# A change to a kernel

A Trainium2 kernel in raw Bass. Each change is traced through the code before it is run; then its result is given, and at the end why.

## The inputs

From the reference program:

~~~python
D_MODEL = 1024
BATCH = 1
SEQ = 512
DEPTH = 1
DEC_BATCH = 1
DEC_SEQ = 512
PAST_LEN = 128
GRID_W = 64
N_MIXERS = 3
EPS = 1e-6
NA_HEADS = 16
NA_HEAD_DIM = D_MODEL // NA_HEADS
NA_MAX_KH = 8
NA_KW = 16
POOL_WINDOWS = (2, 4, 8, 16)
POOL_GROUPS = 4
POOL_GROUP_DIM = D_MODEL // POOL_GROUPS
GLA_HEADS = 4
GLA_DK = D_MODEL // 2
GLA_DV = D_MODEL
GLA_HEAD_K = GLA_DK // GLA_HEADS
GLA_HEAD_V = GLA_DV // GLA_HEADS
GLA_GATE_RANK = 16
GLA_GATE_TAU = 16.0
GLA_CHUNK = 64
GLA_IN_WIDTH = 2 * GLA_DK + 2 * GLA_DV + 2 * GLA_GATE_RANK
N_EXPERTS = 16
EC_CAPACITY = 2
D_EXPERT = 2048
kernel_name = 'hybrid_bidir_encoder_na_pool_gla_ec'
_drawn_inputs = setup_inputs
def setup_inputs(seed: int = 0) -> dict:
    key = jax.random.key(seed)
    ks = jax.random.split(key, 24)
    n_a, n_b, n_c = _mixer_counts()
    nrm = jax.random.normal
    f32 = jnp.float32
    return {
        'x_prompt': nrm(ks[0], (BATCH, SEQ, D_MODEL), f32),
        'x_sample': nrm(ks[1], (DEC_BATCH, DEC_SEQ, D_MODEL), f32),
        'norm_mix_g': 1.0 + 0.02 * nrm(ks[2], (DEPTH, D_MODEL), f32),
        'norm_ffn_g': 1.0 + 0.02 * nrm(ks[3], (DEPTH, D_MODEL), f32),
        'final_norm_g': 1.0 + 0.02 * nrm(ks[4], (D_MODEL,), f32),
        'na_w_qkv': nrm(ks[5], (n_a, D_MODEL, 3 * D_MODEL), f32) * D_MODEL ** -0.5,
        'na_rpb': 0.02 * nrm(ks[6], (n_a, NA_HEADS, 2 * NA_MAX_KH - 1, 2 * NA_KW - 1), f32),
        'na_w_o': nrm(ks[7], (n_a, D_MODEL, D_MODEL), f32) * D_MODEL ** -0.5,
        'pool_w': nrm(ks[8], (n_b, POOL_GROUPS, POOL_GROUP_DIM, POOL_GROUP_DIM), f32) * POOL_GROUP_DIM ** -0.5,
        'pool_scale': 1.0 + 0.02 * nrm(ks[9], (n_b, D_MODEL), f32),
        'gla_w_in': nrm(ks[10], (n_c, D_MODEL, GLA_IN_WIDTH), f32) * D_MODEL ** -0.5,
        'gla_w_gate_f': nrm(ks[11], (n_c, GLA_GATE_RANK, GLA_DK), f32) * GLA_GATE_RANK ** -0.5,
        'gla_b_gate_f': 0.1 * nrm(ks[12], (n_c, GLA_DK), f32),
        'gla_w_gate_b': nrm(ks[13], (n_c, GLA_GATE_RANK, GLA_DK), f32) * GLA_GATE_RANK ** -0.5,
        'gla_b_gate_b': 0.1 * nrm(ks[14], (n_c, GLA_DK), f32),
        'gla_norm_g': 1.0 + 0.02 * nrm(ks[15], (n_c, GLA_DV), f32),
        'gla_w_o': nrm(ks[16], (n_c, GLA_DV, D_MODEL), f32) * GLA_DV ** -0.5,
        'router_w': nrm(ks[17], (DEPTH, D_MODEL, N_EXPERTS), f32) * D_MODEL ** -0.5,
        'moe_w_gate': nrm(ks[18], (DEPTH, N_EXPERTS, D_MODEL, D_EXPERT), f32) * D_MODEL ** -0.5,
        'moe_w_up': nrm(ks[19], (DEPTH, N_EXPERTS, D_MODEL, D_EXPERT), f32) * D_MODEL ** -0.5,
        'moe_w_down': nrm(ks[20], (DEPTH, N_EXPERTS, D_EXPERT, D_MODEL), f32) * D_EXPERT ** -0.5,
    }
def setup_inputs(seed=0):
    import zlib
    import numpy as np
    out = dict(_drawn_inputs(seed))
    spreads = {}
    factors = {'norm_mix_g': 5.91, 'norm_ffn_g': 3.479, 'final_norm_g': 2.87, 'na_rpb': 7.863}
    for name, (base, spread) in spreads.items():
        noise = np.random.default_rng([zlib.crc32(name.encode()), seed]).standard_normal(out[name].shape)
        drawn = base * np.exp(spread * noise) if base else spread * noise
        out[name] = __import__('jax').numpy.asarray(drawn.astype(out[name].dtype))
    for name, factor in factors.items():
        out[name] = (out[name] * factor).astype(out[name].dtype)
    return out
~~~

## The kernel

This version passes the check below. Parts that the changes do not touch are left out, as marked.

~~~python
import numpy as np
import concourse.bass as bass
from concourse import mybir
from contextlib import ExitStack
F32 = mybir.dt.float32
F32R = mybir.dt.float32r
U32 = mybir.dt.uint32
ALU = mybir.AluOpType
ACT = mybir.ActivationFunctionType
AX = mybir.AxisListType
P = 128
D = 1024
T = 512
TRUNKS = 2
GRID_W = 64
ROWS = T // GRID_W
KW = 16
KH = 8
HEADS = 16
HD = D // HEADS
E = 16
CAP = 2 * T // E
F = 2048
EPS = 1e-6
MASKED = -1e30
KC = D // P
TILES = T // P
QCOLS = GRID_W // TILES
WIN = 2 * P
WIN_COL = [min(max(QCOLS * i - KW // 2, 0), GRID_W - WIN // ROWS) for i in range(TILES)]
KIND = [0, 1, 1, 2]
PAIRED = 2
HALF_TILES = TILES // 2
GROUP = 4
GROUPS = HEADS // GROUP
GC = GROUP * HD
RAW_SLOTS = 8
SLOTS = 4
PAIR = 2048
HALF = F // 2
BANK = 512
LINE = 512
FRONT_Q = TRUNKS * GROUPS
GU_PAIRS = 8
D_PAIRS = 4
OUT_JOBS = [(f"w{n}", b) for n, b in enumerate((5, 0, 1, 5, 0, 1, 5, 0))]
QK_JOBS = [("q0", 5), ("k0", 0), ("q1", 1), ("k1", 5)]
STAGES = {
    "pre": QK_JOBS,
    "first": [("v0", 0), ("v1", 1), *QK_JOBS],
    "inner": [("v0", 0), ("v1", 1), *OUT_JOBS, *QK_JOBS],
    "last": [("v0", 0), ("v1", 1), *OUT_JOBS, *[(f"o{n}", b) for n, b in enumerate((1, 5, 0, 1, 5, 0, 1, 0))]],
}
PAIRS = [("q", 0), ("k", 0), ("v", 0), ("q", 1), ("k", 1), ("v", 1), ("w", 0), ("q", 2), ("k", 2), ("v", 2), ("w", 1),
         ("q", 3), ("k", 3), ("v", 3), ("w", 2), ("w", 3)]
SLOT = {"pre": dict(q=0, k=1), "first": dict(v=2, q=3, k=0), "inner": dict(v=1, w=2, q=3, k=0), "last": dict(v=1, w=2, o=3)}
FRONT_PAIRS = TRUNKS * len(PAIRS)
ROUTER_BANKS = (2, 6)
NORM_BANKS = (2, 3, 6, 7)
K_BANK = 5
def stage_name(g):
    return {0: "first", GROUPS - 1: "last"}.get(g, "inner") if isinstance(g, int) else "inner"
def jobs_before(b, g, bank):
    pre, first, inner, last = (sum(k == bank for _, k in STAGES[n]) for n in ("pre", "first", "inner", "last"))
    at = b * (pre + first + (GROUPS - 2) * inner + last)
    if g is None:
        return at
    return at + pre + {"first": 0, "inner": first + (g - 1) * inner, "last": first + (GROUPS - 2) * inner}[stage_name(g)]
def turn(b, g, job):
    jobs = STAGES["pre" if g is None else stage_name(g)]
    at = [n for n, _ in jobs].index(job)
    bank = jobs[at][1]
    return bank, jobs_before(b, g, bank) + sum(k == bank for _, k in jobs[:at])
AHEAD = 3
FIN_POOL = (2, 3)
FIN_SQUARE = 6
FIN_VECTOR = tuple(t for t in range(TRUNKS * TILES) if t not in FIN_POOL)
HT_AFTER = 6
def encoder_kernel(nc, x, g_mix, g_ffn_col, g_ffn, g_fin, w_qkv, bias, w_o, router_w, w_gate, w_up, w_down, identity, y):
    h_dram = nc.dram_tensor("h_rows", [TRUNKS * T, D], F32).ap()
    u_dram = nc.dram_tensor("u_rows", [TRUNKS * T, D], F32).ap()
    wqkv_v = w_qkv.rearrange("(k p) n -> p k n", p=P)
    wo_v = w_o.rearrange("(k p) n -> p k n", p=P)
    with ExitStack() as ctx:
        def sb(name, shape, dt=F32):
            return ctx.enter_context(nc.sbuf_tensor(name, shape, dt))
        def sem(name):
            return ctx.enter_context(nc.semaphore(name))
        ident = sb("ident", [P, P])
# ... lines 90 to 94 left out
        ssq = sb("ssq", [P, 28])
        var = sb("var", [P, 28])
        sdev = sb("sdev", [P, 28])
        rstd = sb("rstd", [P, 28])
        newt = sb("newt", [P, 3, 28])
# ... lines 100 to 111 left out
        def sb_line(name, shape, dt=F32):
            return ctx.enter_context(nc.sbuf_tensor(name, shape, dt, align_bytes=LINE))
        with ExitStack() as front:
            ut_high = front.enter_context(nc.sbuf_tensor("ut_high", [P, KC * T], F32R, align_bytes=LINE))
            ut_rest = front.enter_context(nc.sbuf_tensor("ut_rest", [P, KC * T], F32R, align_bytes=LINE))
# ... lines 117 to 127 left out
        with ExitStack() as attention:
            v_off = attention.enter_context(nc.sbuf_tensor("v_off", [P, TILES - 1, GC], F32, align_bytes=LINE))
            bias_sb = attention.enter_context(nc.sbuf_tensor("bias_sb", [P, 2, 3, WIN], F32, align_bytes=LINE))
            ot_high = attention.enter_context(nc.sbuf_tensor("ot_high", [P, 2, T], F32R, align_bytes=LINE))
            ot_rest = attention.enter_context(nc.sbuf_tensor("ot_rest", [P, 2, T], F32R, align_bytes=LINE))
        h_more = sb_line("h_more", [P, TILES, D])
        early_t = early[:, :].rearrange("p (i d) -> p i d", i=TILES)
# ... lines 135 to 150 left out
        ps = ctx.enter_context(nc.psum_tensor("ps", [P, 8 * BANK], F32))
        def bank(b, n=1):
            return ps[:, b * BANK:(b + n) * BANK]
# ... lines 154 to 156 left out
        xe_in = [[sem(f"xe_in{b}{i}") for i in range(TILES)] for b in range(TRUNKS)]
# ... lines 158 to 173 left out
        ssq_xa, ssq_xd = sem("ssq_xa"), sem("ssq_xd")
        ssq_f = sem("ssq_f")
        rstd_x = sem("rstd_x")
# ... lines 177 to 179 left out
        var_done = sem("var_done")
        sdev_done = sem("sdev_done")
        norm_step = sem("norm_step")
        xe_done = sem("xe_done")
        scaled = sem("scaled")
        xs_done = sem("xs_done")
        xt_front = sem("xt_front")
        uth_done = sem("uth_done")
        utr_done = sem("utr_done")
# ... lines 189 to 225 left out
        def body_q(e, i):
            return FRONT_Q + GU_PAIRS // SLOTS + (2 * (GU_PAIRS + D_PAIRS) // SLOTS) * e + i // SLOTS
        def body_turn(e, i):
            return GU_PAIRS // RAW_SLOTS + (2 * (GU_PAIRS + D_PAIRS) // RAW_SLOTS) * e + i // RAW_SLOTS
        def pairs_before(e):
            return SLOTS * (body_q(e, 0) - FRONT_Q)
        def wait_full(eng, b, g, job):
            bank, before = turn(b, g, job)
            eng.wait_ge(full[bank], before + 1)
            return bank
        def wait_copied(eng, b, g, job):
            bank, before = turn(b, g, job)
            eng.wait_ge(free[bank], before + 1)
        ot_last = [ut_high[:, n * 2 * T:(n + 1) * 2 * T].rearrange("p (f t) -> p f t", f=2) for n in range(2)]
        def ot_of(g):
            return ot_last if stage_name(g) == "last" else (ot_high, ot_rest)
        def head_count(b, g):
            return HEADS * b + GROUP * g
        @block.sync
        def _(sp):
            def load(q, j, src):
                if not (isinstance(q, int) and q == 0):
                    sp.wait_ge(rest_done, SLOTS * (q - 1) + j + 1)
                sp.dma_start(raw[:, j, :].rearrange("p (k n) -> p k n", k=src.shape[1]), src).then_inc(raw_in[j], 16)
            def gate_up_rows(e, h, jj):
                rows_ = (w_gate, w_up)[jj % 2][bass.ds(e * D + (jj // 2) * 2 * P, 2 * P), h * HALF:(h + 1) * HALF]
                return rows_.rearrange("(k p) n -> p k n", p=P)
            def down_rows(e, h, jj):
                return w_down[bass.ds(e * F + h * HALF + jj * 2 * P, 2 * P), :].rearrange("(k p) n -> p k n", p=P)
            def load_pair(e, i, src):
                sp.wait_ge(rest_done, SLOTS * (body_q(e, i) - RAW_SLOTS // SLOTS) + i % SLOTS + 1)
                r = i % RAW_SLOTS
                sp.dma_start(raws[r].rearrange("p (k n) -> p k n", k=src.shape[1]), src).then_inc(raw_in[r], 16)
            def load_first(i):
                if i < SLOTS:
                    return load(FRONT_Q, i, gate_up_rows(0, 0, i))
                if i < SLOTS + 2:
                    sp.wait_ge(voff_in, 32 * TRUNKS * GROUPS)
                elif i == SLOTS + 2:
                    sp.wait_ge(s_mm, HEADS * TRUNKS)
                else:
                    sp.wait_ge(max_done, TILES * HEADS * TRUNKS)
                src = gate_up_rows(0, 0, i)
                sp.dma_start(raws[i].rearrange("p (k n) -> p k n", k=src.shape[1]), src).then_inc(raw_in[i], 16)
            def load_nth(n):
                if n >= FRONT_PAIRS:
                    return load_first(n - FRONT_PAIRS)
                what, g = PAIRS[n % len(PAIRS)]
                if what == "w":
                    src = wo_v[:, 2 * g:2 * g + 2, :]
                else:
                    c = "qkv".index(what) * D + g * GC
                    src = wqkv_v[:, :, c:c + GC]
                load(n // SLOTS, n % SLOTS, src)
            def load_bias(b, g, p):
                if g == GROUPS:
                    b, g = b + 1, 0
                if b >= TRUNKS:
                    return
                if b or g:
                    sp.wait_ge(max_done, TILES * (head_count(b, g) - GROUP + PAIRED * (p + 1)))
                if p and g == 0:
                    sp.wait_ge(xt_front, KC * (b + 1))
                h = GROUP * g + PAIRED * p
                sp.dma_start(bias_of[p].rearrange("p a c k -> p a (c k)"),
                             bias[h * P:(h + PAIRED) * P, :].rearrange("(a p) k -> p a k", p=P)).then_inc(bias_in[p], 16)
            for i in range(TILES):
                sp.dma_start(early_t[:, i, :], x[i * P:(i + 1) * P, :]).then_inc(xe_in[0][i], 16)
            sp.dma_start(ident[:, :], identity).then_inc(const_in, 16)
            sp.dma_start(g_col[:, :], g_mix).then_inc(const_in, 16)
            for n in range(SLOTS):
# ... lines 297 to 321 left out
            def load_run(e, i, rows_of, of, h, count):
                for jj in range(count):
                    load_pair(e, i + jj, rows_of(of, h, jj))
# ... lines 325 to 333 left out
                sp.wait_ge(fin_done, n + 1)
                sp.dma_start(y[t * P:(t + 1) * P, :], h_rows[t // TILES][:, t % TILES, :]).then_inc(y_out, 16)
            sp.wait_ge(y_out, 16 * len(FIN_VECTOR))
        @block.gpsimd
        def _(pool):
            def load_grow(g):
                pool.dma_start(grow[:, :], g.broadcast_to([P, D])).then_inc(grow_in, 16)
            def rows_of(buf, dram, b, lo=0, hi=TILES):
                return buf[:, lo:hi, :], dram[b * T + lo * P:b * T + hi * P, :].rearrange("(i p) d -> p i d", p=P)
            pool.wait_ge(xe_in[0][TILES - 1], 16)
            pool.dma_start(*rows_of(xh, x, 0)).then_inc(xh_in, 16)
            load_grow(g_ffn)
            for b in range(TRUNKS):
                if b:
                    pool.wait_ge(u_out, 32 * b)
                    pool.wait_ge(h_out, 16 * b)
                    pool.dma_start(*rows_of(xh, x, b)).then_inc(xh_in, 16)
                if b + 1 < TRUNKS:
                    pool.wait_ge(s_mm, HEADS * (b + 1))
                    for i in range(TILES):
                        if i == 2:
                            pool.wait_ge(max_done, TILES * HEADS * (b + 1))
                        pool.dma_start(early_t[:, i, :], x[(b + 1) * T + i * P:(b + 1) * T + (i + 1) * P, :]).then_inc(xe_in[b + 1][i], 16)
                for k in full:
                    pool.wait_ge(free[k], jobs_before(b + 1, None, k))
# ... lines 359 to 361 left out
                for i in range(TILES):
                    pool.wait_ge(scaled, TILES * b + i + 1)
                    nc.gpsimd.tensor_tensor(arena[:, i, :], arena[:, i, :], grow[:, :], ALU.mult).then_inc(xs_done, 1)
                    if i % 2:
                        pool.wait_ge(xs_done, TILES * b + i + 1)
# ... lines 367 to 369 left out
            def gather(e):
                pool.indirect_dma_start(xg, None, u_dram, bass.IndirectOffsetOnAxis(ap=rows[:, e:e + 1], axis=0)).then_inc(gathered, 16)
# ... lines 372 to 376 left out
            for e in range(E - 1):
# ... lines 378 to 384 left out
                pool.indirect_dma_start(h_dram, bass.IndirectOffsetOnAxis(ap=rows[:, e:e + 1], axis=0), ys, None,
                                        compute_op=ALU.add).then_inc(scattered, 16)
            pool.wait_ge(scattered, 16 * (E - 1))
            last_rows = bass.IndirectOffsetOnAxis(ap=rows[:, E - 1:E], axis=0)
# ... lines 389 to 393 left out
            for n, t in enumerate(FIN_POOL):
                pool.wait_ge(fin_scaled, n + 1)
                row = h_rows[t // TILES][:, t % TILES, :]
                nc.gpsimd.tensor_tensor(row, row, grow[:, :], ALU.mult).then_inc(fin_pool, 1)
                pool.wait_ge(fin_pool, n + 1)
                pool.dma_start(y[t * P:(t + 1) * P, :], row).then_inc(y_pool, 16)
# ... lines 400 to 402 left out
            pool.indirect_dma_start(y, last_rows, last_h, None).then_inc(y_pool, 16)
            pool.wait_ge(y_pool, 16 * (len(FIN_POOL) + 1))
        @block.scalar
        def _(act):
            def high(q, j):
                act.wait_ge(raw_in[j], 16 * (q + 1))
                nc.scalar.copy(w_high[:, j, :], raw[:, j, :]).then_inc(high_done, 1)
            def square(c, src, i, junk, done):
                nc.scalar.activation(junk, src[:, i, :], ACT.Square, accum_out=ssq[:, TILES * c + i:TILES * c + i + 1]).then_inc(done, 1)
            def root(c):
                act.wait_ge(var_done, c + 1)
                cols = slice(TILES * c, TILES * (c + 1) if c < 3 * TRUNKS else TILES * c + 1)
                nc.scalar.activation(sdev[:, cols], var[:, cols], ACT.Sqrt).then_inc(sdev_done, 1)
            def exponentials(A, hh):
                act.wait_ge(nmx_done, A + hh + 1)
                for i in range(TILES):
                    nc.scalar.activation(scores[hh % 2][:, i, :], scores[hh % 2][:, i, :], ACT.Exp, bias=nmx[:, hh % 2, i:i + 1],
                                         accum_out=psum_row[:, hh % 2, i:i + 1]).then_inc(exp_done, 1)
            def copy_pt(A, hh):
                act.wait_ge(pt_mm, A + hh + 1)
                nc.scalar.copy(pt[:, 512:1024], bank(3)).then_inc(pt_act, 1)
            def copy_v(b, g, part):
                k = wait_full(act, b, g, f"v{part}")
                nc.scalar.copy(v[:, 2 * part:2 * part + 2, :].rearrange("p i n -> p (i n)"), bank(k)).then_inc(free[k], 1)
            def shift_v(b, g):
                wait_copied(act, b, g, "v0")
                wait_copied(act, b, g, "v1")
                act.dma_start(v_off[0:HD, :, :], v[HD:P, 0:TILES - 1, :]).then_inc(voff_in, 16)
                act.dma_start(v_off[HD:P, :, :], v[0:HD, 1:TILES, :]).then_inc(voff_in, 16)
            def copy_q(b, g, m):
                k = wait_full(act, b, g, f"q{m}")
                nc.scalar.mul(qt[:, m, :], bank(k), HD ** -0.5).then_inc(free[k], 1)
            def split_ot(A, g, p):
                act.wait_ge(pv_mm, A + PAIRED * (p + 1))
                nc.scalar.copy(ot_of(g)[0][:, p, :], bank(4)).then_inc(oth_done, 1)
            def next_high(b, g, what, last_job, q):
                wait_full(act, b, g, last_job)
                high(q, SLOT["pre" if g is None else stage_name(g)][what])
            def x_squares(b, i):
                act.wait_ge(xe_in[b][i], 16)
                if i:
                    act.wait_ge(ssq_xa, 2 * b + 1)
                square(b, early_t, i, arena[:, 0, :], ssq_xa)
            def split_x(b):
                for kc in range(KC):
                    act.wait_ge(xt_front, KC * b + kc + 1)
                    nc.scalar.activation(ut_high[:, kc * T:(kc + 1) * T], bank(NORM_BANKS[kc % 4]), ACT.Copy,
                                         scale=g_col[:, kc:kc + 1]).then_inc(uth_done, 1)
            def before_groups(b):
                copy_q(b, None, 0)
                copy_q(b, None, 1)
                next_high(b, None, "q", "q1", SLOTS * b + 1)
            def h_squares(b, i):
                wait_copied(act, b, GROUPS - 1, f"o{2 * i}")
                wait_copied(act, b, GROUPS - 1, f"o{2 * i + 1}")
                if i:
                    act.wait_ge(ssq_h, TILES * b + i)
                square(TRUNKS + b, xh, i, squares_junk, ssq_h)
            def copy_h(b, i):
                act.wait_ge(rt_mm, 2 * (TILES * b + i) + 1)
                nc.scalar.copy(rt[i % 2][:, 0:BANK], bank(ROUTER_BANKS[i % 2])).then_inc(rt_act, 1)
            def scale_h(b):
                act.wait_ge(rstd_done, b + 1)
                act.wait_ge(rt_used, TILES * (b + 1))
                for i in range(TILES):
                    at = TILES * (TRUNKS + b) + i
                    nc.scalar.activation(arena[:, i, :], xh[:, i, :], ACT.Copy, scale=rstd[:, at:at + 1]).then_inc(scaled, 1)
            def exp_logits(b):
                act.wait_ge(lg_step, 3 * (b + 1))
                nc.scalar.activation(lg[:, :, :], lg[:, :, :], ACT.Exp).then_inc(lexp_done, 1)
            def group(b, g):
                A = head_count(b, g)
# ... lines 475 to 509 left out
                    exponentials(A, 2)
                    copy_pt(A, 1)
                    exponentials(A, 3)
                    split_ot(A, g, 0)
                    copy_pt(A, 2)
                    copy_pt(A, 3)
                    next_high(b, g, "w", "w7", at)
                    split_ot(A, g, 1)
            act.sem_inc(ys_done, 1)
            for i in (0, 2):
                x_squares(0, i)
            root(0)
            high(0, 0)
            act.wait_ge(const_in, 16 * 2)
            split_x(0)
            for j in range(1, SLOTS):
                high(0, j)
            before_groups(0)
            for b in range(TRUNKS):
                group(b, 0)
                with act.Fori(1, GROUPS - 1) as g:
# ... lines 531 to 553 left out
            def step_silu(s, used_by_gate_up):
                act.wait_ge(pair_used, used_by_gate_up)
                nc.scalar.activation(silu, bank(0, 2), ACT.Silu).then_inc(silu_done, 1)
            def rows_high(e):
                act.wait_ge(xt_mm, e + 1)
                nc.scalar.copy(xt_high[:, :], bank(6, 2)).then_inc(xth_done, 1)
            def hidden_high(s):
                act.wait_ge(ht_mm, s + 1)
                nc.scalar.copy(ht_high[:, :], bank(6, 2)).then_inc(hth_done, 1)
            def result(e, used_by_down):
                act.wait_ge(pair_used, used_by_down)
                act.wait_ge(ys_free, e + 1)
                nc.scalar.activation(ys, bank(4, 2), ACT.Copy, scale=gate_w[:, bass.ds(e, 1)]).then_inc(ys_done, 1)
            def highs(e, lo, hi):
                for i in range(lo, hi):
                    q, before = (FRONT_Q + i // SLOTS, 0) if e is None else (body_q(e, i), body_turn(e, i))
                    act.wait_ge(pair_used, SLOTS * (q - FRONT_Q - 1) + i % SLOTS + 1)
                    act.wait_ge(raw_in[i % RAW_SLOTS], 16 * ((FRONT_Q if i % RAW_SLOTS < SLOTS else 0) + before + 1))
                    nc.scalar.copy(w_high[:, i % SLOTS, :], raws[i % RAW_SLOTS]).then_inc(high_done, 1)
            rows_high(0)
# ... lines 574 to 592 left out
            def h_square(t):
                c, i = t // TILES, t % TILES
                n = t - (t > FIN_SQUARE)
                act.wait_ge(h_in[c], 16)
                if n >= 2:
                    act.wait_ge(ssq_f, n - 1)
                square(4 + c, h_rows[c], i, (xg, ys)[n % 2], ssq_f)
            def scale(n, t):
                c, i = t // TILES, t % TILES
                act.wait_ge(rstd_f, c + 1)
                nc.scalar.activation(h_rows[c][:, i, :], h_rows[c][:, i, :], ACT.Copy,
                                     scale=rstd[:, TILES * (4 + c) + i:TILES * (4 + c) + i + 1]).then_inc(fin_scaled, 1)
            highs(E - 1, 12, 13)
            h_square(0)
# ... lines 607 to 621 left out
            act.wait_ge(h_done, 1)
            act.wait_ge(ssq_f, TRUNKS * TILES - 1)
            nc.scalar.activation(xg, last_h, ACT.Square, accum_out=ssq[:, 24:25]).then_inc(ssq_l, 1)
            root(6)
        @block.vector
        def _(dve):
            def rest(q, j, r=None):
                dve.wait_ge(high_done, SLOTS * q + j + 1)
                nc.vector.tensor_tensor(w_rest[:, j, :], raws[j if r is None else r], w_high[:, j, :].bitcast(F32), ALU.subtract).then_inc(rest_done, 1)
            def one_over_rms(c):
                cols = slice(TILES * c, TILES * (c + 1) if c < 3 * TRUNKS else TILES * c + 1)
                if c < TRUNKS:
                    dve.wait_ge(ssq_xa, 2 * (c + 1))
                    dve.wait_ge(ssq_xd, 2 * (c + 1))
                elif c < 2 * TRUNKS:
                    dve.wait_ge(ssq_h, TILES * (c % TRUNKS + 1))
                elif c < 3 * TRUNKS:
                    dve.wait_ge(ssq_f, TILES * (c % TRUNKS + 1) - (c % TRUNKS))
                    if c % TRUNKS:
                        dve.wait_ge(ssq_fd, 1)
                else:
                    dve.wait_ge(ssq_l, 1)
                nc.vector.tensor_scalar(var[:, cols], ssq[:, cols], 1.0 / D, EPS, ALU.mult, ALU.add).then_inc(var_done, 1)
                dve.wait_ge(sdev_done, c + 1)
                n = 4 * c
                nc.vector.reciprocal(newt[:, 0, cols], sdev[:, cols]).then_inc(norm_step, 1)
                dve.wait_ge(norm_step, n + 1)
                nc.vector.tensor_tensor(newt[:, 1, cols], newt[:, 0, cols], newt[:, 0, cols], ALU.mult).then_inc(norm_step, 1)
                dve.wait_ge(norm_step, n + 2)
                nc.vector.tensor_tensor(newt[:, 2, cols], newt[:, 1, cols], var[:, cols], ALU.mult).then_inc(norm_step, 1)
                dve.wait_ge(norm_step, n + 3)
                nc.vector.tensor_scalar(newt[:, 1, cols], newt[:, 2, cols], -0.5, 1.5, ALU.mult, ALU.add).then_inc(norm_step, 1)
                dve.wait_ge(norm_step, n + 4)
                done = (rstd_x, rstd_done, rstd_f, rstd_l)[c // TRUNKS]
                nc.vector.tensor_tensor(rstd[:, cols], newt[:, 0, cols], newt[:, 1, cols], ALU.mult).then_inc(done, 1)
                dve.wait_ge(done, c % TRUNKS + 1)
            def normalise(c, dst, src, i, done):
                nc.vector.scalar_tensor_tensor(out=dst[:, i, :], in0=src[:, i, :], scalar=rstd[:, TILES * c + i:TILES * c + i + 1],
                                               in1=grow[:, :], op0=ALU.mult, op1=ALU.mult).then_inc(done, 1)
            def biased(A, b, g, hh):
                p, half = hh // 2, hh % 2
                dve.wait_ge(s_mm, A + hh + 1)
                dve.wait_ge(bias_in[p], 16 * (GROUPS * b + g + 1))
                nc.vector.memset(nmx[:, hh % 2, :], 0.0)
                for i in range(TILES):
                    a, tile = i // HALF_TILES, HALF_TILES * half + i % HALF_TILES
                    nc.vector.tensor_tensor_reduce(out=scores[hh % 2][:, i, :], in0=ps[:, 6 * BANK + i * WIN:6 * BANK + (i + 1) * WIN],
                                                   in1=bias_of[p][:, a, KIND[tile], :], scale=1.0, scalar=-3e38, op0=ALU.add,
                                                   op1=ALU.max, accum_out=mx[:, hh % 2, i:i + 1]).then_inc(max_done, 1)
                dve.wait_ge(max_done, TILES * (A + hh + 1))
                nc.vector.tensor_scalar(nmx[:, hh % 2, :], mx[:, hh % 2, :], -1.0, None, ALU.mult).then_inc(nmx_done, 1)
            def copy_pt(A, hh):
                dve.wait_ge(pt_mm, A + hh + 1)
                nc.vector.tensor_copy(pt[:, 0:512], bank(2)).then_inc(pt_dve, 1)
            def normalise_rows(A, hh):
                s = hh % 2
                dve.wait_ge(exp_done, TILES * (A + hh + 1))
                nc.vector.reciprocal(rinv[:, s, :], psum_row[:, s, :]).then_inc(rinv_done, 1)
                dve.wait_ge(rinv_done, A + hh + 1)
                for i in range(TILES):
                    nc.vector.tensor_scalar(scores[s][:, i, :], scores[s][:, i, :], rinv[:, s, i:i + 1], None, ALU.mult).then_inc(norm_done, 1)
            def copy_k(b, g, m):
                k = wait_full(dve, b, g, f"k{m}")
                nc.vector.tensor_copy(kt[:, m, :], bank(k)).then_inc(free[k], 1)
            def split_ot(b, g, p):
                dve.wait_ge(oth_done, 2 * (GROUPS * b + g) + p + 1)
                high, low = ot_of(g)
                nc.vector.tensor_tensor(low[:, p, :], bank(4), high[:, p, :].bitcast(F32), ALU.subtract).then_inc(ot_done, 1)
            def add_out(b, g, what, lo, hi):
                for n in range(lo, hi):
                    k = wait_full(dve, b, g, f"{what}{n}")
                    part = xh[:, n // 2, (n % 2) * BANK:(n % 2 + 1) * BANK]
                    nc.vector.tensor_tensor(part, bank(k), part, ALU.add).then_inc(free[k], 1)
            def x_squares(b, i):
                dve.wait_ge(xe_in[b][i], 16)
                if i > 1:
                    dve.wait_ge(ssq_xd, 2 * b + 1)
                at = TILES * b + i
                nc.vector.tensor_tensor_reduce(out=arena[:, 2, :], in0=early_t[:, i, :], in1=early_t[:, i, :], scale=1.0,
                                               scalar=0.0, op0=ALU.mult, op1=ALU.add, accum_out=ssq[:, at:at + 1]).then_inc(ssq_xd, 1)
            def x_scale(b):
                for i in range(TILES):
                    nc.vector.tensor_scalar(early_t[:, i, :], early_t[:, i, :], rstd[:, TILES * b + i:TILES * b + i + 1], None,
                                            ALU.mult).then_inc(xe_done, 1)
            def copy_h(b, i):
                dve.wait_ge(rt_mm, 2 * (TILES * b + i) + 2)
                nc.vector.tensor_copy(rt[i % 2][:, BANK:2 * BANK], bank(ROUTER_BANKS[i % 2] + 1)).then_inc(rt_dve, 1)
            def split_x(b):
                for kc in range(KC):
                    dve.wait_ge(uth_done, KC * b + kc + 1)
                    nc.vector.scalar_tensor_tensor(out=ut_rest[:, kc * T:(kc + 1) * T], in0=bank(NORM_BANKS[kc % 4]),
                                                   scalar=g_col[:, kc:kc + 1], in1=ut_high[:, kc * T:(kc + 1) * T].bitcast(F32),
                                                   op0=ALU.mult, op1=ALU.subtract).then_inc(utr_done, 1)
            def before_groups(b):
                copy_k(b, None, 0)
                rest(SLOTS * b + 1, 0)
                copy_k(b, None, 1)
            def group(b, g):
                A = head_count(b, g)
                kind = stage_name(g)
# ... lines 722 to 782 left out
                    if b + 1 < TRUNKS:
                        x_squares(b + 1, 1)
                    add_out(b, g, "o", 5, 7)
                    copy_h(b, 2)
                    add_out(b, g, "o", 7, 8)
                    if b + 1 < TRUNKS:
                        x_squares(b + 1, 3)
            for i in (1, 3):
                x_squares(0, i)
            one_over_rms(0)
            x_scale(0)
            rest(0, 0)
            split_x(0)
            dve.wait_ge(rw_in, 16 * 2)
            nc.vector.tensor_tensor(rw[:, :, :], rw[:, :, :], gf_col[:, :].rearrange("p (k a) -> p k a", a=1).broadcast_to([P, KC, E]),
                                    ALU.mult).then_inc(rw_done, 1)
            for j in range(1, SLOTS):
                rest(0, j)
            before_groups(0)
            for b in range(TRUNKS):
                dve.wait_ge(xh_in, 16 * (b + 1))
                if b:
                    dve.wait_ge(u_out, 32 * b)
                group(b, 0)
                with dve.Fori(1, GROUPS - 1) as g:
                    group(b, g)
                group(b, GROUPS - 1)
                if b + 1 < TRUNKS:
# ... lines 811 to 819 left out
                dve.wait_ge(rt_used, TILES * (b + 1))
                nc.vector.tensor_tensor(lg[:, :, :], logits, spread(rstd[:, TILES * (TRUNKS + b):TILES * (TRUNKS + b + 1)]), ALU.mult).then_inc(lg_step, 1)
                dve.wait_ge(lg_step, 3 * b + 1)
                nc.vector.tensor_reduce(lstat[:, b, 0, :], lg[:, :, :], AX.X, ALU.max).then_inc(lg_step, 1)
                dve.wait_ge(lg_step, 3 * b + 2)
                nc.vector.tensor_tensor(lg[:, :, :], lg[:, :, :], spread(lstat[:, b, 0, :]), ALU.subtract).then_inc(lg_step, 1)
                dve.wait_ge(lexp_done, b + 1)
                nc.vector.tensor_reduce(lstat[:, b, 1, :], lg[:, :, :], AX.X, ALU.add).then_inc(aff_done, 1)
                dve.wait_ge(aff_done, 3 * b + 1)
                nc.vector.reciprocal(lstat[:, b, 2, :], lstat[:, b, 1, :]).then_inc(aff_done, 1)
                dve.wait_ge(aff_done, 3 * b + 2)
                nc.vector.tensor_tensor(aff[:, :, b * E:(b + 1) * E], lg[:, :, :], spread(lstat[:, b, 2, :]), ALU.mult).then_inc(aff_done, 1)
                dve.wait_ge(aff_done, 3 * b + 3)
                if b + 1 < TRUNKS:
                    before_groups(b + 1)
            count = 0
            def link(instruction):
                nonlocal count
                count += 1
                instruction.then_inc(top_step, 1)
                dve.wait_ge(top_step, count)
# ... lines 841 to 858 left out
            link(nc.vector.tensor_copy(rows[0:CAP, :], bank(1)[0:CAP, 2 * E:3 * E]))
            nc.vector.tensor_scalar(rows[CAP:P, :], bank(1)[CAP:P, 3 * E:4 * E], float(T), None, ALU.add).then_inc(route_done, 1)
            def step_hidden(s):
                dve.wait_ge(silu_done, s + 1)
                nc.vector.tensor_tensor(hid, bank(2, 2), silu, ALU.mult).then_inc(hid_done, 1)
            def rows_rest(e):
                dve.wait_ge(xth_done, e + 1)
                nc.vector.tensor_tensor(xt_rest[:, :], bank(6, 2), xt_high[:, :].bitcast(F32), ALU.subtract).then_inc(xtr_done, 1)
            def hidden_rest(s):
                dve.wait_ge(hth_done, s + 1)
                nc.vector.tensor_tensor(ht_rest[:, :], bank(6, 2), ht_high[:, :].bitcast(F32), ALU.subtract).then_inc(htr_done, 1)
            def rests(e, lo, hi):
                for i in range(lo, hi):
                    rest(FRONT_Q + i // SLOTS if e is None else body_q(e, i), i % SLOTS, i % RAW_SLOTS)
# ... lines 873 to 899 left out
            def finish(t):
                normalise(4 + t // TILES, h_rows[t // TILES], h_rows[t // TILES], t % TILES, fin_done)
# ... lines 902 to 906 left out
            nc.vector.tensor_tensor_reduce(out=hid, in0=part, in1=part, scale=1.0, scalar=0.0, op0=ALU.mult, op1=ALU.add,
                                           accum_out=ssq[:, at:at + 1]).then_inc(ssq_fd, 1)
            dve.wait_ge(last_in, 16)
            dve.wait_ge(pair_used, pairs_before(E - 1) + GU_PAIRS + 2 * D_PAIRS)
            nc.vector.scalar_tensor_tensor(out=last_h, in0=bank(4, 2), scalar=gate_w[:, E - 1:E], in1=last_h,
                                           op0=ALU.mult, op1=ALU.add).then_inc(h_done, 1)
            one_over_rms(5)
            finish(4)
# ... lines 915 to 918 left out
            nc.vector.scalar_tensor_tensor(out=last_h, in0=last_h, scalar=rstd[:, 24:25], in1=grow[:, :],
                                           op0=ALU.mult, op1=ALU.mult).then_inc(last_done, 1)
        @block.tensor
        def _(pe):
            def products(terms):
                for part in range(3):
                    for out, lh, lr, rh, rr, start, stop in terms:
                        lhs, rhs = ((lh, rh), (lh, rr), (lr, rh))[part]
                        done = nc.tensor.matmul(out, lhs, rhs, start=start and part == 0, stop=stop and part == 2)
                return done
            def w(j, lo, n):
                return w_high[:, j, lo:lo + n], w_rest[:, j, lo:lo + n]
            def open_job(b, g, job):
                bank_, before = turn(b, g, job)
                if not (isinstance(before, int) and before == 0):
                    pe.wait_ge(free[bank_], before)
                return bank_
            def pair_ready(n):
                pe.wait_ge(rest_done, n + 1)
            def project_t(b, g, job, n):
                k = open_job(b, g, job)
                if job[1] == "0":
                    pair_ready(n)
                m = int(job[1])
                for kc in range(KC):
                    if g is None and job == "q0":
                        pe.wait_ge(utr_done, KC * b + kc + 1)
                    at = slice(kc * T, (kc + 1) * T)
                    last = products([(bank(k), *w(SLOT["pre" if g is None else stage_name(g)][job[0]], kc * GC + m * P, P),
                                      ut_high[:, at], ut_rest[:, at], kc == 0, kc == KC - 1)])
                last.then_inc(full[k], 1)
            def project_v(b, g, part, n):
                k = open_job(b, g, f"v{part}")
                if part == 0:
                    pair_ready(n)
                for i in (2 * part, 2 * part + 1):
                    for kc in range(KC):
                        at = slice(kc * T + i * P, kc * T + (i + 1) * P)
                        last = products([(bank(k)[:, (i % 2) * GC:(i % 2 + 1) * GC], ut_high[:, at], ut_rest[:, at],
                                          *w(SLOT[stage_name(g)]["v"], kc * GC, GC), kc == 0, kc == KC - 1)])
                last.then_inc(full[k], 1)
            def project_out(b, g, what, lo, hi, n):
                if lo == 0:
                    pair_ready(n)
                high, low = ot_last if what == "o" else (ot_high, ot_rest)
                for t in range(lo, hi):
                    k = open_job(b, g, f"{what}{t}")
                    i, half = t // 2, t % 2
                    for f in range(2):
                        last = products([(bank(k), high[:, f, i * P:(i + 1) * P], low[:, f, i * P:(i + 1) * P],
                                          *w(SLOT[stage_name(g)][what], f * D + half * BANK, BANK), f == 0, f == 1)])
                    last.then_inc(full[k], 1)
# ... lines 971 to 988 left out
            def turn_probabilities(A, hh):
                pe.wait_ge(norm_done, TILES * (A + hh + 1))
                for i in range(TILES):
                    for c in range(2):
                        at = 2 * BANK + i * WIN + c * P
                        last = nc.tensor.transpose(ps[:, at:at + P], scores[hh % 2][:, i, c * P:(c + 1) * P], ident[:, :])
                last.then_inc(pt_mm, 1)
# ... lines 996 to 1015 left out
            def group(b, g):
                A = head_count(b, g)
# ... lines 1018 to 1080 left out
            def turn_h(b, i):
                wait_copied(pe, b, GROUPS - 1, f"o{2 * i}")
                wait_copied(pe, b, GROUPS - 1, f"o{2 * i + 1}")
                if i >= 2:
                    pe.wait_ge(rt_act, TILES * b + i - 1)
                    pe.wait_ge(rt_dve, TILES * b + i - 1)
                for kc in range(KC):
                    last = nc.tensor.transpose(bank(ROUTER_BANKS[i % 2], 2)[:, kc * P:(kc + 1) * P], xh[:, i, kc * P:(kc + 1) * P], ident[:, :])
                    if kc % (KC // 2) == KC // 2 - 1:
                        last.then_inc(rt_mm, 1)
            def logits(b, i):
                pe.wait_ge(rw_done, 1)
                pe.wait_ge(rt_act, TILES * b + i + 1)
                for kc in range(KC):
                    if kc == KC // 2:
                        pe.wait_ge(rt_dve, TILES * b + i + 1)
                    last = nc.tensor.matmul(bank(4)[:, i * E:(i + 1) * E], rt[i % 2][:, kc * P:(kc + 1) * P], rw[:, kc, :],
                                            start=kc == 0, stop=kc == KC - 1)
                last.then_inc(rt_used, 1)
            def turn_x(b):
                pe.wait_ge(xe_done, TILES * (b + 1))
                for kc in range(KC):
                    if kc >= len(NORM_BANKS):
                        pe.wait_ge(utr_done, KC * b + kc - len(NORM_BANKS) + 1)
                    for i in range(TILES):
                        last = nc.tensor.transpose(bank(NORM_BANKS[kc % 4])[:, i * P:(i + 1) * P], early_t[:, i, kc * P:(kc + 1) * P], ident[:, :])
                    last.then_inc(xt_front, 1)
            def before_groups(b):
                n = len(PAIRS) * b
                for job, pair in (("q0", n), ("k0", n + 1), ("q1", n), ("k1", n + 1)):
                    project_t(b, None, job, pair)
            pe.wait_ge(const_in, 16 * 2)
            turn_x(0)
            before_groups(0)
            for b in range(TRUNKS):
                if b:
                    pe.wait_ge(lg_step, 3 * b)
                group(b, 0)
                with pe.Fori(1, GROUPS - 1) as g:
                    group(b, g)
                group(b, GROUPS - 1)
                if b + 1 < TRUNKS:
# ... lines 1123 to 1133 left out
            def rows_t(e, before):
                pe.wait_ge(gathered, 16 * (e + 1))
                if before is not None:
                    pe.wait_ge(htr_done, before)
                for kc in range(KC):
                    last = nc.tensor.transpose(bank(6, 2)[:, kc * P:(kc + 1) * P], xg[:, kc * P:(kc + 1) * P], ident[:, :])
                last.then_inc(xt_mm, 1)
            def gate_up(s, q_of):
                for i in range(GU_PAIRS):
                    j = i % SLOTS
                    pe.wait_ge(rest_done, SLOTS * q_of(i) + j + 1)
                    for k in range(2):
                        kc = 2 * (i // 2) + k
                        at = slice(kc * P, (kc + 1) * P)
                        last = products([(bank(2 * (i % 2) + n), xt_high[:, at], xt_rest[:, at], *w(j, k * HALF + n * BANK, BANK),
                                          kc == 0, kc == KC - 1) for n in range(2)])
                    last.then_inc(pair_used, 1)
            def down(s, h, q_of, lo, first=0, end=D_PAIRS, lhs=(ht_high, ht_rest)):
                pe.wait_ge(htr_done, s + 1)
                for i in range(lo + first, lo + end):
                    j = i % SLOTS
                    pe.wait_ge(rest_done, SLOTS * q_of(i) + j + 1)
                    for k in range(2):
                        c = 2 * (i - lo) + k
                        at = slice(c * P, (c + 1) * P)
                        last = products([(bank(4 + n), lhs[0][:, at], lhs[1][:, at], *w(j, k * D + n * BANK, BANK),
                                          h == 0 and c == 0, h == 1 and c == 7) for n in range(2)])
                    last.then_inc(pair_used, 1)
            def hidden_t(s):
                pe.wait_ge(hid_done, s + 1)
                for c in range(HALF // P):
                    last = nc.tensor.transpose(bank(6, 2)[:, c * P:(c + 1) * P], hid[:, c * P:(c + 1) * P], ident[:, :])
                last.then_inc(ht_mm, 1)
# ... lines 1167 to 1188 left out
def bias_layout(rpb):
    q, k = np.arange(P), np.arange(WIN)
    out = []
    for i in (0, 1, 3):
        qc, kcol = QCOLS * i + q // ROWS, WIN_COL[i] + k // ROWS
        start = np.clip(qc - KW // 2, 0, GRID_W - KW)
        inside = (kcol[None] >= start[:, None]) & (kcol[None] < start[:, None] + KW)
        dr = (k % ROWS)[None] - (q % ROWS)[:, None] + KH - 1
        dc = np.where(inside, kcol[None] - qc[:, None] + KW - 1, 0)
        out.append(np.where(inside[None], rpb[:, dr, dc], np.float32(MASKED)))
    return np.ascontiguousarray(np.stack(out, 2).reshape(HEADS * P, 3 * WIN))
def kernel(x_prompt, x_sample, norm_mix_g, norm_ffn_g, final_norm_g, na_w_qkv, na_rpb, na_w_o, pool_w, pool_scale,
# ... lines 1201 to 1222 left out
    args = {n: nc.dram_tensor(n, a.shape, mybir.dt.from_np(a.dtype), kind="ExternalInput").ap() for n, a in arrays.items()}
    y = nc.dram_tensor("y", (TRUNKS * T, D), F32, kind="ExternalOutput").ap()
# ... lines 1225 to 1228 left out
~~~

## The check

Each version is built for the chip and then run in the instruction-level simulator with its race detector on. The run must end, and the outputs must be finite and agree with the reference within bounds. A version can fail by a data race, a semaphore race, a deadlock, NaN or inf, wrong values, a read of memory that it has not written, or a refusal by the build. The simulator fills memory that was never written with NaN and refuses most reads of bytes that still belong to an earlier tile.

## Change 1, to the kernel above

~~~diff
--- before.py
+++ after.py
@@ -57,6 +57,7 @@
 FRONT_PAIRS = TRUNKS * len(PAIRS)
 ROUTER_BANKS = (2, 6)
 NORM_BANKS = (2, 3, 6, 7)
+FIRST_BANKS = (2, 3, 6, 7, 4, 1, 0, 5)
 K_BANK = 5
 def stage_name(g):
     return {0: "first", GROUPS - 1: "last"}.get(g, "inner") if isinstance(g, int) else "inner"
@@ -340,7 +341,7 @@
                 pool.dma_start(grow[:, :], g.broadcast_to([P, D])).then_inc(grow_in, 16)
             def rows_of(buf, dram, b, lo=0, hi=TILES):
                 return buf[:, lo:hi, :], dram[b * T + lo * P:b * T + hi * P, :].rearrange("(i p) d -> p i d", p=P)
-            pool.wait_ge(xe_in[0][TILES - 1], 16)
+            pool.wait_ge(utr_done, KC)
             pool.dma_start(*rows_of(xh, x, 0)).then_inc(xh_in, 16)
             load_grow(g_ffn)
             for b in range(TRUNKS):
@@ -409,8 +410,11 @@
                 nc.scalar.copy(w_high[:, j, :], raw[:, j, :]).then_inc(high_done, 1)
             def square(c, src, i, junk, done):
                 nc.scalar.activation(junk, src[:, i, :], ACT.Square, accum_out=ssq[:, TILES * c + i:TILES * c + i + 1]).then_inc(done, 1)
+            def first_root(lo):
+                act.wait_ge(var_done, lo // 2 + 1)
+                nc.scalar.activation(sdev[:, lo:lo + 2], var[:, lo:lo + 2], ACT.Sqrt).then_inc(sdev_done, 1)
             def root(c):
-                act.wait_ge(var_done, c + 1)
+                act.wait_ge(var_done, c + 2)
                 cols = slice(TILES * c, TILES * (c + 1) if c < 3 * TRUNKS else TILES * c + 1)
                 nc.scalar.activation(sdev[:, cols], var[:, cols], ACT.Sqrt).then_inc(sdev_done, 1)
             def exponentials(A, hh):
@@ -446,7 +450,8 @@
             def split_x(b):
                 for kc in range(KC):
                     act.wait_ge(xt_front, KC * b + kc + 1)
-                    nc.scalar.activation(ut_high[:, kc * T:(kc + 1) * T], bank(NORM_BANKS[kc % 4]), ACT.Copy,
+                    k = NORM_BANKS[kc % 4] if b else FIRST_BANKS[kc]
+                    nc.scalar.activation(ut_high[:, kc * T:(kc + 1) * T], bank(k), ACT.Copy,
                                          scale=g_col[:, kc:kc + 1]).then_inc(uth_done, 1)
             def before_groups(b):
                 copy_q(b, None, 0)
@@ -516,9 +521,11 @@
                     next_high(b, g, "w", "w7", at)
                     split_ot(A, g, 1)
             act.sem_inc(ys_done, 1)
-            for i in (0, 2):
-                x_squares(0, i)
-            root(0)
+            nc.scalar.preload_act_table(ACT.Sqrt)
+            x_squares(0, 0)
+            first_root(0)
+            x_squares(0, 2)
+            first_root(2)
             high(0, 0)
             act.wait_ge(const_in, 16 * 2)
             split_x(0)
@@ -628,6 +635,24 @@
             def rest(q, j, r=None):
                 dve.wait_ge(high_done, SLOTS * q + j + 1)
                 nc.vector.tensor_tensor(w_rest[:, j, :], raws[j if r is None else r], w_high[:, j, :].bitcast(F32), ALU.subtract).then_inc(rest_done, 1)
+            def first_over_rms(lo):
+                cols, n = slice(lo, lo + 2), 2 * lo
+                dve.wait_ge(ssq_xa, lo // 2 + 1)
+                dve.wait_ge(ssq_xd, lo // 2 + 1)
+                nc.vector.tensor_scalar(var[:, cols], ssq[:, cols], 1.0 / D, EPS, ALU.mult, ALU.add).then_inc(var_done, 1)
+                dve.wait_ge(sdev_done, lo // 2 + 1)
+                nc.vector.reciprocal(newt[:, 0, cols], sdev[:, cols]).then_inc(norm_step, 1)
+                dve.wait_ge(norm_step, n + 1)
+                nc.vector.tensor_tensor(newt[:, 1, cols], newt[:, 0, cols], newt[:, 0, cols], ALU.mult).then_inc(norm_step, 1)
+                dve.wait_ge(norm_step, n + 2)
+                nc.vector.tensor_tensor(newt[:, 2, cols], newt[:, 1, cols], var[:, cols], ALU.mult).then_inc(norm_step, 1)
+                dve.wait_ge(norm_step, n + 3)
+                nc.vector.tensor_scalar(newt[:, 1, cols], newt[:, 2, cols], -0.5, 1.5, ALU.mult, ALU.add).then_inc(norm_step, 1)
+                dve.wait_ge(norm_step, n + 4)
+                nc.vector.tensor_tensor(rstd[:, cols], newt[:, 0, cols], newt[:, 1, cols], ALU.mult).then_inc(rstd_x, 1)
+                dve.wait_ge(rstd_x, lo // 2 + 1)
+                for i in range(lo, lo + 2):
+                    nc.vector.tensor_scalar(early_t[:, i, :], early_t[:, i, :], rstd[:, i:i + 1], None, ALU.mult).then_inc(xe_done, 1)
             def one_over_rms(c):
                 cols = slice(TILES * c, TILES * (c + 1) if c < 3 * TRUNKS else TILES * c + 1)
                 if c < TRUNKS:
@@ -642,8 +667,8 @@
                 else:
                     dve.wait_ge(ssq_l, 1)
                 nc.vector.tensor_scalar(var[:, cols], ssq[:, cols], 1.0 / D, EPS, ALU.mult, ALU.add).then_inc(var_done, 1)
-                dve.wait_ge(sdev_done, c + 1)
-                n = 4 * c
+                dve.wait_ge(sdev_done, c + 2)
+                n = 4 * c + 4
                 nc.vector.reciprocal(newt[:, 0, cols], sdev[:, cols]).then_inc(norm_step, 1)
                 dve.wait_ge(norm_step, n + 1)
                 nc.vector.tensor_tensor(newt[:, 1, cols], newt[:, 0, cols], newt[:, 0, cols], ALU.mult).then_inc(norm_step, 1)
@@ -654,7 +679,7 @@
                 dve.wait_ge(norm_step, n + 4)
                 done = (rstd_x, rstd_done, rstd_f, rstd_l)[c // TRUNKS]
                 nc.vector.tensor_tensor(rstd[:, cols], newt[:, 0, cols], newt[:, 1, cols], ALU.mult).then_inc(done, 1)
-                dve.wait_ge(done, c % TRUNKS + 1)
+                dve.wait_ge(done, c % TRUNKS + (2 if c < TRUNKS else 1))
             def normalise(c, dst, src, i, done):
                 nc.vector.scalar_tensor_tensor(out=dst[:, i, :], in0=src[:, i, :], scalar=rstd[:, TILES * c + i:TILES * c + i + 1],
                                                in1=grow[:, :], op0=ALU.mult, op1=ALU.mult).then_inc(done, 1)
@@ -709,7 +734,8 @@
             def split_x(b):
                 for kc in range(KC):
                     dve.wait_ge(uth_done, KC * b + kc + 1)
-                    nc.vector.scalar_tensor_tensor(out=ut_rest[:, kc * T:(kc + 1) * T], in0=bank(NORM_BANKS[kc % 4]),
+                    k = NORM_BANKS[kc % 4] if b else FIRST_BANKS[kc]
+                    nc.vector.scalar_tensor_tensor(out=ut_rest[:, kc * T:(kc + 1) * T], in0=bank(k),
                                                    scalar=g_col[:, kc:kc + 1], in1=ut_high[:, kc * T:(kc + 1) * T].bitcast(F32),
                                                    op0=ALU.mult, op1=ALU.subtract).then_inc(utr_done, 1)
             def before_groups(b):
@@ -789,16 +815,15 @@
                         x_squares(b + 1, 3)
             for i in (1, 3):
                 x_squares(0, i)
-            one_over_rms(0)
-            x_scale(0)
+                first_over_rms(i - 1)
             rest(0, 0)
             split_x(0)
+            for j in range(1, SLOTS):
+                rest(0, j)
+            before_groups(0)
             dve.wait_ge(rw_in, 16 * 2)
             nc.vector.tensor_tensor(rw[:, :, :], rw[:, :, :], gf_col[:, :].rearrange("p (k a) -> p k a", a=1).broadcast_to([P, KC, E]),
                                     ALU.mult).then_inc(rw_done, 1)
-            for j in range(1, SLOTS):
-                rest(0, j)
-            before_groups(0)
             for b in range(TRUNKS):
                 dve.wait_ge(xh_in, 16 * (b + 1))
                 if b:
@@ -1110,7 +1135,12 @@
                 for job, pair in (("q0", n), ("k0", n + 1), ("q1", n), ("k1", n + 1)):
                     project_t(b, None, job, pair)
             pe.wait_ge(const_in, 16 * 2)
-            turn_x(0)
+            for i in range(TILES):
+                pe.wait_ge(xe_done, i + 1)
+                for kc in range(KC):
+                    last = nc.tensor.transpose(bank(FIRST_BANKS[kc])[:, i * P:(i + 1) * P], early_t[:, i, kc * P:(kc + 1) * P], ident[:, :])
+                    if i == TILES - 1:
+                        last.then_inc(xt_front, 1)
             before_groups(0)
             for b in range(TRUNKS):
                 if b:
~~~

### Trace

1. The diff, hunk by hunk.
- `FIRST_BANKS = (2, 3, 6, 7, 4, 1, 0, 5)`: one PSUM bank per `kc`.
- Pool: the first `xh` load waits `utr_done >= 8` instead of `xe_in[0][3]`.
- ACT: `first_root(lo)` is new; `root(c)` waits `var_done >= c + 2`.
- ACT `split_x`: for `b == 0` it reads `FIRST_BANKS[kc]`.
- ACT start: a table preload, then squares and roots in two halves.
- DVE: `first_over_rms(lo)` on `var`, `newt`, `rstd`, `early_t`.
- DVE `one_over_rms`: `sdev_done`, `norm_step` and `rstd_x` thresholds move.
- DVE `split_x`: banks from `FIRST_BANKS` for `b == 0`.
- DVE start: two halves; the `rw` scaling moves after `before_groups(0)`.
- PE: `turn_x(0)` becomes a loop with `i` outside and `kc` inside, over eight banks.

2. Do the halves of the first norm wait in a circle? ACT does `x_squares(0, 0)`, so `ssq_xa` = 1, then waits `var_done >= 1`. DVE does tile 1, so `ssq_xd` = 1, passes both waits for `lo = 0` and raises `var_done` to 1. ACT raises `sdev_done` to 1 and DVE continues. For `lo = 2`, ACT does tile 2 (`ssq_xa` = 2) and waits `var_done >= 2`; DVE has done tile 3 (`ssq_xd` = 2). Every wait of one of the two engines on the other has its producer earlier in the opposite stream, so there is no circle.

3. Do the counts fit? `norm_step`: `lo = 0` has n = 0 and ends at 4; `lo = 2` has n = 4 and ends at 8. `one_over_rms(1)` has n = 8. `var_done` and `sdev_done` stand at 2 after the first norm, so c = 1 waits 3 and c = 6 waits 8. `rstd_x` stands at 2, and c = 1 waits 1 + 2 = 3. For c = 2 and up, `done` waits 1 or 2 on its own semaphore, as before. Whether an omitted line waits on `rstd_x` or `var_done` is not visible; the printed counts agree.

4. Is `early_t` scaled in place before its squares are read? Tile 0 is read by ACT, and `ssq_xa >= 1` is waited on before the scaling. Tile 1 is covered by `ssq_xd >= 1`, and tiles 2 and 3 by the counts of 2. `rstd[:, i:i + 1]` is read as a scalar after `dve.wait_ge(rstd_x, lo // 2 + 1)`, which respects the Trainium skill's warning that the pipeline flush on the Vector engine does not make a same-engine read after write safe. These accesses are ordered.

5. The junk outputs: `arena[:, 0, :]` is rewritten by ACT after `ssq_xa >= 1`, and `arena[:, 2, :]` by DVE after `ssq_xd >= 1`. Both overwrites are ordered.

6. PE transposes. For i = 0, PE waits `xe_done >= 1` and writes columns 0..127 of banks 2, 3, 6, 7, 4, 1, 0, 5. For i = 3 it waits `xe_done >= 4`, writes columns 384..511 of the same banks, and raises `xt_front` from 1 to 8. ACT reads bank 2 after `xt_front >= 1`, when bank 2 is complete and PE is on bank 3. No bank is reused within this loop, so the dropped `utr_done` waits of `turn_x` are not needed for the transposes. They also held nothing about the projections, which is the next question.

7. After the transposes PE calls `before_groups(0)`. The first job is `("q0", 5)`. `turn(0, None, "q0")` gives bank 5 with `jobs_before(0, None, 5)` = 0 and nothing ahead of it, so `before` is 0 and `open_job` skips its `free[5]` wait. Then `pair_ready(0)` waits `rest_done >= 1`, raised by DVE's `rest(0, 0)`, which stands before `split_x(0)`. For kc = 0 the wait is `pe.wait_ge(utr_done, KC * b + kc + 1)`, so `utr_done >= 1`. The matmul into `bank(k)`, bank 5, then starts.

8. Who still needs bank 5? `FIRST_BANKS[7]` is 5: it holds the transposed x for kc = 7. ACT reads it in `split_x(0)` at kc = 7 after `xt_front >= 8`; DVE reads it after `uth_done >= 8`. Does any wait put those reads ahead of the q0 write? PE has waited only for `utr_done >= 1`, which means kc = 0 of both engines is done. ACT's kc = 7 read waits only on `xt_front`, which PE raised before starting q0. Nothing orders the two in either direction. DVE's kc = 7 read is equally free of PE's kc = 0 matmuls.

9. In the old version kc = 7 sat in `NORM_BANKS[3]` = 7, and banks 2, 3, 6, 7 were disjoint from q0's bank 5, so the early start of q0 was harmless there. Now the stream of q0 over kc = 0..6 accumulates into bank 5 while kc = 7 waits to be read from it. The kc = 0 matmul uses `start=True` and covers all 512 columns of 128 partitions, so the transposed block is overwritten in full. The same bank and quadrants are touched by PE writes and ACT or DVE reads; the Trainium skill says such a pairing is a collision that the hardware does not arbitrate.

10. Do the other shared banks fare the same? k0 uses bank 0 (kc = 6) and q1 uses bank 1 (kc = 5). Both follow q0 in PE order, and q0's kc = 7 waits `utr_done >= 8`, by which time every split has ended. Those two close. Bank 4 has no projection job in "pre". Only bank 5 is exposed.

11. Pool's moved wait: `utr_done >= 8` is raised by DVE's `split_x(0)`, which depends on nothing from Pool. The `xh_in` wait on DVE comes later, after `before_groups(0)`. No hang. The `rw` scaling now follows `before_groups(0)`; its consumer `logits` waits `rw_done >= 1`, so the read is still after the write.

12. `nc.scalar.preload_act_table(ACT.Sqrt)` has no operand in memory; whether the builder accepts that name is not stated, and the verdict does not rest on it.

13. Weighing: the bank 5 overlap holds on every schedule, since PE may start q0 after the first of eight split steps, and it comes in the front of the kernel. It would also spoil the last chunk of the normalised input, but the unordered write against the ACT and DVE reads is met first by the race detector. The expected outcome is a data race in PSUM bank 5.

Verdict before the run: it fails with a data race (chance of passing: 4 in 100).

### Result

The version failed with a data race.

~~~text
PsumBankConflict: PSUM bank conflict (core 0): PE WRITE(ps) and the earlier Activation READ(ps) both use PSUM bank 5, partitions 0-31, and nothing orders them: the earlier instruction is Activation instruction #13 and engine PE is only synchronized with Activation instructions through #6.
Prior Instruction I-705 : ACT Activation wait:S[xt_front]>=8 out=[dt.float32r@ut_high_set+3584:[[4096, 128], [1, 512]]] in=[dt.float32@ps_set+2560:[[4096, 128], [1, 512]], 0, dt.float32@g_col_set+7:[[8, 128], [1, 1]], 0] func=ActivationFunctionType.Copy  update:S[uth_done]++1
Current Instruction I-2838 :  PE Matmult wait:S[utr_done]>=1 out=[dt.float32@ps_set+2560:[[4096, 128], [1, 512]]] in=[dt.float32r@ut_high_set:[[4096, 128], [1, 512]], dt.float32r@w_high_set:[[8192, 128], [1, 128]]] start_tensor_calc=True stop_tensor_calc=False tile_size=(128, 128) tile_position=(0, 0) 
~~~

## Trying a fix

Steps 7 to 9 found it. Bank 5, offset 2560, is `FIRST_BANKS[7]`; Activation #13 reads it after `xt_front` >= 8, while Matmult I-2838 of q0 waits only `utr_done` >= 1, which covers Activation through #6. The repair puts bank 5 in the split that this first wait covers: kc = 0.

~~~diff
--- before.py
+++ after.py
@@ -58,5 +58,5 @@
 ROUTER_BANKS = (2, 6)
 NORM_BANKS = (2, 3, 6, 7)
-FIRST_BANKS = (2, 3, 6, 7, 4, 1, 0, 5)
+FIRST_BANKS = (5, 2, 3, 6, 7, 4, 1, 0)
 K_BANK = 5
 def stage_name(g):
~~~

The wait `utr_done` >= 1 now follows the Vector read of bank 5, which follows the Activation read through `uth_done` >= 1. Banks 1 and 0, at kc = 6 and 7, are reused only after q0 has waited `utr_done` >= 8. No semaphore count or space changes, and all three engines index the same tuple. What remains is a second fault hidden behind the first, most likely a left-out line that relies on `rstd_x`, `var_done` or the old first `xh` wait. Chance of passing: 88 in 100.

The patched version passed the check.

The pass confirms the cause: moving bank 5 to kc = 0 cures the fault, since the existing waits now cover both of its readers before q0 writes. The patched version was not run on a chip. It adds no wait and gives up no printed part of the change. The fear of a second fault in left-out lines was a guess, and the check found none. No other printed place needs mending.

## Why change 1 failed

A PSUM bank may be written again by another engine, in the quadrants that hold the old data, only once something orders the write behind every reader of that data, such as a wait that covers them; `open_job` counts only earlier projection jobs, not the splits. The rule is in the message and on the Trainium skill's PSUM page. Before the change `NORM_BANKS` left bank 5 out, so q0 could start early.

A chip would likely be harmed (not run): that page calls a PE write at the same time as an ACT read of one bank and quadrant a collision returning wrong data. If the `start=True` matmul runs before the kc = 7 block is read, it overwrites that block. The message lists the Activation read as the earlier of the two, so the check reports a missing order, not a block lost in that run.

The trace in hindsight. The trace's forecast was right. Step 8 decided it, after step 7 showed that q0 passes `open_job` without a wait.

Step 6 has one false phrase: the dropped waits "held nothing about the projections". In `turn_x` the last was `utr_done >= 4` (kc = 7, minus 4, plus 1), so PE had four splits behind it before q0. What protected q0 from the four still pending was its choice of a bank outside `NORM_BANKS`.

Step 13 says too much with "the bank 5 overlap holds on every schedule". What holds on every schedule is that no wait orders the two; whether they overlap in time depends on how far ACT and DVE have come when PE starts q0.

The failing run settles step 12's doubt: the simulator ran, so the build took `preload_act_table`. The patched version shows that the recounted thresholds of step 3, which partly rested on omitted lines, hold under the check.

To carry over. When staging data is spread over more PSUM banks, list for each bank the next job that writes it and the wait PE has passed by then; a bank reused by the first job must hold a chunk whose readers that wait already covers, or the job needs a further wait that covers them.
